# A change to a kernel

A Trainium2 kernel in raw Bass. Each change is traced through the code before it is run; then its result is given, and at the end why.

## The inputs

From the reference program:

~~~python
D_MODEL = 1024
BATCH = 1
SEQ = 256
DEPTH = 2
CONV_CH = D_MODEL // 2
CONV_KERNEL = 31
HEAD_DIM = 64
N_HEADS = (D_MODEL // 2) // HEAD_DIM
ATTN_WIDTH = N_HEADS * HEAD_DIM
MOBA_BLOCK = 256
MOBA_TOPK = 3
Q_CHUNK = 128
NUM_BUCKETS = 32
MAX_DISTANCE = 2048
D_FF = ((int(8 * D_MODEL / 3) + 255) // 256) * 256
FFN_CONV = 3
EPS = 1e-6
IN_WIDTH = 2 * CONV_CH + 3 * ATTN_WIDTH + 2 * D_MODEL
IN_SPLITS = (CONV_CH, 2 * CONV_CH, 2 * CONV_CH + ATTN_WIDTH, 2 * CONV_CH + 2 * ATTN_WIDTH,
             2 * CONV_CH + 3 * ATTN_WIDTH, 2 * CONV_CH + 3 * ATTN_WIDTH + D_MODEL)
kernel_name = "hybrid_conformer_moba_gated_trunk"
_drawn_inputs = setup_inputs
def setup_inputs(seed: int = 0) -> dict:
    key = jax.random.key(seed)
    ks = jax.random.split(key, 24)
    f32 = jnp.float32
    def nrm(k, shape, scale):
        return jax.random.normal(k, shape, f32) * scale
    L, D, C, A, F = DEPTH, D_MODEL, CONV_CH, ATTN_WIDTH, D_FF
    return {
        "x": nrm(ks[0], (BATCH, SEQ, D), 1.0),
        "c": nrm(ks[1], (BATCH, D), 1.0),
        "ada_w": nrm(ks[2], (L, D, 6 * D), 0.5 * D ** -0.5),
        "ada_b": nrm(ks[3], (L, 6 * D), 0.02),
        "norm1_g": 1.0 + nrm(ks[4], (L, D), 0.05),
        "w_in": nrm(ks[5], (L, D, IN_WIDTH), D ** -0.5),
        "conv_w": nrm(ks[6], (L, CONV_KERNEL, C), CONV_KERNEL ** -0.5),
        "conv_b": nrm(ks[7], (L, C), 0.02),
        "conv_ln_g": 1.0 + nrm(ks[8], (L, C), 0.05),
        "conv_ln_b": nrm(ks[9], (L, C), 0.02),
        "q_norm_g": 1.0 + nrm(ks[10], (L, HEAD_DIM), 0.05),
        "k_norm_g": 1.0 + nrm(ks[11], (L, HEAD_DIM), 0.05),
        "w_pa": nrm(ks[12], (L, C, D), C ** -0.5),
        "w_pb": nrm(ks[13], (L, A, D), A ** -0.5),
        "w_o": nrm(ks[14], (L, D, D), D ** -0.5),
        "norm2_g": 1.0 + nrm(ks[15], (L, D), 0.05),
        "w_up": nrm(ks[16], (L, D, 2 * F), D ** -0.5),
        "ffn_conv_w": nrm(ks[17], (L, FFN_CONV, 2 * F), FFN_CONV ** -0.5),
        "ffn_conv_b": nrm(ks[18], (L, 2 * F), 0.02),
        "w_down": nrm(ks[19], (L, F, D), F ** -0.5),
        "rel_bias": nrm(ks[20], (N_HEADS, NUM_BUCKETS), 0.5),
    }
def setup_inputs(seed=0):
    import zlib
    import numpy as np
    out = dict(_drawn_inputs(seed))
    spreads = {}
    factors = {'norm1_g': 5.975,
     'conv_b': 8.0,
     'conv_ln_g': 7.045,
     'conv_ln_b': 8.0,
     'q_norm_g': 8.0,
     'k_norm_g': 8.0,
     'ffn_conv_b': 7.095,
     'rel_bias': 2.958}
    for name, (base, spread) in spreads.items():
        noise = np.random.default_rng([zlib.crc32(name.encode()), seed]).standard_normal(out[name].shape)
        drawn = base * np.exp(spread * noise) if base else spread * noise
        out[name] = __import__('jax').numpy.asarray(drawn.astype(out[name].dtype))
    for name, factor in factors.items():
        out[name] = (out[name] * factor).astype(out[name].dtype)
    return out
~~~

## The kernel

This version passes the check below. Parts that the changes do not touch are left out, as marked.

~~~python
import math
from contextlib import ExitStack
import numpy as np
import concourse.bass as bass
from concourse import mybir
F32 = mybir.dt.float32
F32R = mybir.dt.float32r
BF16 = mybir.dt.bfloat16
ALU = mybir.AluOpType
ACT = mybir.ActivationFunctionType
AX = mybir.AxisListType
P = 128
D = 1024
T = 256
DEPTH = 2
CONV_CH = D // 2
TAPS = 31
HD = 64
HEADS = (D // 2) // HD
BUCKETS = 32
MAX_DISTANCE = 2048
D_FF = ((int(8 * D / 3) + 255) // 256) * 256
FTAPS = 3
EPS = 1e-6
KD = D // P
KC = CONV_CH // P
TT = T // P
PAIRS = D_FF // (2 * P)
KF = 2 * D_FF // P
CH = 2048
MASKED = -1.0e30
QKV = (0, 1, 4, 5, 6, 7)
CONV = (2, 3, 8, 9)
N_GATE = 10
N_PB = 18
N_PA = 20
N_WO = 22
N_FFN = 26
N_SPLIT = N_FFN + 3 * PAIRS
ADA_GROUPS = 6 * D // 512
ADA_FIRST = 4
# ... lines 42 to 47 stand in the diff
LOOKAHEAD = 2
def ada_group_after(n):
    g = ADA_FIRST + (n - ADA_AFTER) // 2
    if n >= ADA_AFTER and (n - ADA_AFTER) % 2 == 0 and g < ADA_GROUPS - ADA_LAST:
        return g
    return None
def stream_order():
    order = [("ada", a) for a in range(2 * ADA_FIRST)]
    order.insert(ADA_FIRST, ("split", 0))
    for n in range(N_SPLIT):
        if n > 0:
            order.append(("split", n))
        g = ada_group_after(n - LOOKAHEAD)
        if g is not None:
            order += [("ada", 2 * g), ("ada", 2 * g + 1)]
        if n - LOOKAHEAD == N_FFN - 1:
            order += [("ada", a) for a in range(2 * (ADA_GROUPS - ADA_LAST), 2 * ADA_GROUPS)]
# ... lines 65 to 67 left out
RAW_OF = {what: r for r, what in enumerate(ORDER)}
# ... lines 69 to 80 left out
V_FB = V_FW + FTAPS * KF
V_AB = V_FB + KF
NV = V_AB + 6 * KD
# ... lines 84 to 87 left out
CONV_OPS = [(tap, t) for half in (0, 2) for tap in range(TAPS) for t in (half, half + 1)]
CONV_FROM = 4
# ... lines 90 to 92 left out
def conv_share(n):
    at = n - CONV_FROM
    if not 0 <= at < len(CONV_SHARES):
        return []
    return range(sum(CONV_SHARES[:at]), sum(CONV_SHARES[:at + 1]))
assert sum(CONV_SHARES) == len(CONV_OPS)
def trunk(nc, stream, x_in, c_in, packs_in, rel_in, onehot_in, ident_in, out):
    ctx = ExitStack()
    with ctx:
        def sb(name, shape, dt=F32):
            return ctx.enter_context(nc.sbuf_tensor(name, shape, dt))
        def sem(name):
            return ctx.enter_context(nc.semaphore(name))
# ... lines 106 to 108 left out
        x = sb("x", [P, KD, T])
        h_hi = sb("h_hi", [P, KD, T], F32R)
        h_lo = sb("h_lo", [P, KD, T], F32R)
        work = sb("work", [P, KD, T])
# ... lines 113 to 119 stand in the diff
        lin = sb("lin", [P, KC, T])
        a_hi = sb("a_hi", [P, KC, T], F32R)
        a_lo = sb("a_lo", [P, KC, T], F32R)
# ... lines 123 to 129 stand in the diff
        probs = k_tok[:, :, 0:3 * P]
        pT = sb("pT", [P, 2, 3 * P])
        o_tok = q_tok
        u = gates[:, 0:4, :]
        f_hi = a_hi[:, :, :].rearrange("p (a b) t -> p a b t", a=2)
        f_lo = a_lo[:, :, :].rearrange("p (a b) t -> p a b t", a=2)
        packs = sb("packs", [P, DEPTH, NV])
        vec = sb("vec", [P, NV])
        mod = sb("mod", [P, 6 * KD])
# ... lines 139 to 145 stand in the diff
        neg_half = sb("neg_half", [P, 16])
        stat = sb("stat", [P, TT])
        rstd = sb("rstd", [P, TT])
        diag = sb("diag", [P, TT, P])
# ... lines 150 to 155 left out
        onehot = gates[0:BUCKETS + 1, 8:10, :].rearrange("p a t -> p (a t)")[:, 0:TABLE]
        table = gates[0:HEADS, 10:12, :].rearrange("p a t -> p (a t)")[:, 0:TABLE]
        table_dram = nc.dram_tensor("table_scratch", (HEADS, TABLE), F32, kind="Internal").ap()
        def bias_of(h, cols):
            whole = bias[:, h, :]
            return bass.AP(tensor=whole.tensor, offset=whole.offset + T - 1 - cols.start,
                           ap=[whole.ap[0], [-1, cols.stop - cols.start]])
        bank = [ctx.enter_context(nc.psum_tensor(f"bank{i}", [P, 512], F32)) for i in range(8)]
# ... lines 164 to 167 left out
        ada_used = sem("ada_used")
        row_ev = sem("row_ev")
        modt = sem("modt")
        mod_done = sem("mod_done")
# ... lines 172 to 190 left out
        cn_done = sem("cn_done")
# ... lines 192 to 224 left out
        u_conv = sem("u_conv")
        u_silu = sem("u_silu")
        f_done = sem("f_done")
# ... lines 228 to 233 stand in the diff
        table_mm = sem("table_mm")
        table_ev = sem("table_ev")
        table_out = sem("table_out")
# ... lines 237 to 239 left out
        def raw_need(L, r, uses_more=0):
            return L * (16 * USES[r % RAW_SLOTS]) + (16 * (r // RAW_SLOTS + 1) + 16 * uses_more)
        def wo_place(j, t):
            if (j, t) == (3, 1):
                return 5, slice(0, T)
            return (2 + j) % 4, slice(t * T, (t + 1) * T)
        block = ctx.enter_context(nc.Block())
        @block.sync
        def _(sp):
            def fetch(r_of_all, slot):
                sp.dma_start(raw[slot][:, :], stream[r_of_all, :, :]).then_inc(raw_full[slot], 16)
            def load(L, r):
# ... lines 252 to 259 left out
                else:
                    sp.wait_ge(ada_used, L * N_ADA + (n + 1))
                fetch(L * N_RAW + r, r % RAW_SLOTS)
            sp.dma_start(x[:, :, :], x_in).then_inc(ld_small[0], 16)
            sp.dma_start(cT[:, :], c_in).then_inc(ld_small[1], 16)
# ... lines 265 to 281 left out
        def _(pool):
            nc.gpsimd.memset(ones[:, :], 1.0)
# ... lines 284 to 286 left out
            nc.gpsimd.memset(cond[:, :, :], 0.0).then_inc(const_done, 1)
# ... lines 288 to 294 left out
            with pool.Fori(0, DEPTH) as L:
                pool.wait_ge(x_upd, L * (2 * KD) + KD)
                nc.gpsimd.tensor_copy(vec[:, :], packs[:, L, :]).then_inc(vec_done, 1)
# ... lines 298 to 309 left out
        def _(act):
            act.dma_start(ident[:, :], ident_in).then_inc(ld_small[3], 16)
            act.dma_start(rel[0:BUCKETS, :], rel_in).then_inc(ld_small[4], 16)
# ... lines 313 to 319 stand in the diff
                    r = RAW_OF[("split", n)]
                    act.wait_ge(raw_full[r % RAW_SLOTS], raw_need(L, r, it))
                    if n >= SPLIT_SLOTS:
# ... lines 323 to 337 stand in the diff
                        act.wait_ge(x_upd, L * (2 * KD) + (i * KD + c + 2))
                        nc.scalar.activation(work[:, c:c + 2, :], x[:, c:c + 2, :],
                                             ACT.Square).then_inc(sq_x, 1)
                def high_h(i, half):
                    act.wait_ge(gs_done, L * 4 + (2 + half if i == 0 else 4))
                    for c in range(4 * half, 4 * half + 4):
                        act.wait_ge(xn_done, L * 8 + i * 4 + c // 2 + 1)
                        shift = m_shift(i, c)
                        nc.scalar.activation(h_hi[:, c, :], work[:, c, :], ACT.Identity,
                                             bias=mod[:, shift:shift + 1],
# ... lines 348 to 363 stand in the diff
                def qk_squares(m):
                    act.wait_ge(used, L * N_SPLIT + QKV[2 * m + 1] + 1)
                    for tt in range(TT):
                        if m == 1:
                            act.wait_ge(qk_red, L * 2 * TT + tt + 1)
                        nc.scalar.activation(lin[:, 2 * tt:2 * tt + 2, :],
                                             bank[tt][:, :].rearrange("p (a t) -> p a t", a=2),
                                             ACT.Square).then_inc(qk_sq, 1)
                def qk_copy(m):
                    if m == 0:
                        act.wait_ge(gs_done, L * 4 + 1)
                    for b in range(2):
                        act.wait_ge(qk_tr, L * 4 + 2 * m + b + 1)
                        dst = (qT if m == 0 else kT)[:, 2 * b:2 * b + 2, :]
                        gain = qg8[:, 0:1] if m == 0 else vec[:, V_KG:V_KG + 1]
                        nc.scalar.activation(dst, bank[4 + b][:, :].rearrange("p (a t) -> p a t", a=2),
# ... lines 380 to 384 left out
                def gate_copy(j, func):
# ... lines 386 to 388 left out
                    nc.scalar.activation(gates[:, 2 * j:2 * j + 2, :],
# ... lines 390 to 411 left out
                def ln_squares():
                    act.wait_ge(cen_done, L + 1)
                    nc.scalar.activation(lin[:, :, :], acc[:, :, :], ACT.Square).then_inc(sq_ln, 1)
                def ln_tail():
                    act.wait_ge(cn_done, L + 1)
                    for t in range(KC):
                        nc.scalar.activation(lin[:, t, :], acc[:, t, :], ACT.Sigmoid,
                                             bias=vec[:, V_LB + t:V_LB + t + 1],
                                             scale=vec[:, V_LG + t:V_LG + t + 1]).then_inc(ln_sig, 1)
# ... lines 421 to 423 left out
                def gate_sigmoids():
                    for part in (gates[:, 0:KD, :], gates[:, KD:KD + 2, :]):
# ... lines 426 to 432 left out
                def m_high(i):
                    act.wait_ge(m_done, L * 4 + i + 1)
                    nc.scalar.activation(h_hi[:, 2 * i:2 * i + 2, :], gates[:, 2 * i:2 * i + 2, :],
                                         ACT.Copy).then_inc(m_hi_done, 1)
                for n in range(N_FFN):
# ... lines 438 to 453 left out
                    if n in (QKV[1], QKV[3]):
                        qk_squares(QKV.index(n) // 2)
                    if n == QKV[5]:
                        v_copy()
                    if n in (CONV[1], CONV[3]):
# ... lines 459 to 475 stand in the diff
                split(N_FFN + 3)
                def ffn(i, first, parity, opening=False):
                    for s in range(2):
# ... lines 479 to 481 left out
                        for t in range(2):
                            col = 2 * i + t + s * (KF // 2)
                            b = bank[2 * parity + s]
                            nc.scalar.activation(u[:, 2 * s + t, :], b[:, t * T:(t + 1) * T], ACT.Identity,
                                                 bias=at(V_FB, col), scale=at(V_FW + 2 * KF, col)).then_inc(u_ev, 1)
                    act.wait_ge(u_conv, L * 8 * PAIRS + i * 8 + 8)
                    nc.scalar.activation(u[:, 2:4, :], u[:, 2:4, :], ACT.Silu).then_inc(u_silu, 1)
                    act.wait_ge(f_done, L * PAIRS + i + 2)
                    nc.scalar.activation(f_hi[:, parity, :, :], u[:, 0:2, :], ACT.Copy).then_inc(f_hi_done, 1)
                def at(base, col):
                    if isinstance(col, int):
                        return vec[:, base + col:base + col + 1]
                    return vec[:, bass.ds(col + base, 1)]
# ... lines 495 to 510 left out
        def _(dve):
            dve.sem_inc(lo_done, RAW_SLOTS)
            dve.sem_inc(f_done, 1)
            dve.wait_ge(ld_small[4], 16)
            nc.vector.memset(rel[BUCKETS:BUCKETS + 1, :], MASKED).then_inc(rel_done, 1)
            dve.wait_ge(table_mm, 1)
            nc.vector.tensor_copy(table[:, :], bank[0][0:HEADS, 0:TABLE]).then_inc(table_ev, 1)
# ... lines 518 to 523 stand in the diff
                    r = RAW_OF[("split", n)]
                    dve.wait_ge(hi_done, L * N_SPLIT + it * RAW_SLOTS + n + 1)
                    nc.vector.tensor_tensor(w_lo[slot][:, :], raw[r % RAW_SLOTS][:, :],
                                            w_hi[slot][:, :].bitcast(F32), ALU.subtract).then_inc(lo_done, 1)
                def mean_square(i, width, b):
                    dve.wait_ge(stat_mm, L * 3 + i + 1)
                    nc.vector.tensor_scalar(stat[:, :], bank[b][:, 256:256 + TT], 1.0 / width, EPS,
                                            ALU.mult, ALU.add).then_inc(stat_ev, 1)
                def diagonal(i):
                    dve.wait_ge(rstd_done, L * 3 + i + 1)
                    for tt in range(TT):
                        last = nc.vector.tensor_scalar(diag[:, tt, :], ident[:, :], rstd[:, tt:tt + 1], None,
# ... lines 536 to 543 left out
                def norm_gain(i, half=None):
                    if i == 0:
                        sc, dst = mod[:, 8 * half + 4:8 * half + 8], slice(4 * half, 4 * half + 4)
                    else:
                        sc, dst = mod[:, M_SC2:M_SC2 + KD], slice(0, KD)
                    g = vec[:, (V_G2 if i else V_G1) + dst.start:(V_G2 if i else V_G1) + dst.stop]
                    nc.vector.scalar_tensor_tensor(gs[:, i, dst], sc, 1.0, g,
                                                   op0=ALU.add, op1=ALU.mult).then_inc(gs_done, 1)
                def low_h(i, half):
                    for c in range(4 * half, 4 * half + 5):
                        if c < 4 * half + 4:
                            shift = m_shift(i, c)
                            dve.wait_ge(hi_h, L * 16 + i * 8 + c + 1)
                            nc.vector.tensor_scalar(work[:, c, :], work[:, c, :], gs[:, i, c:c + 1],
                                                    mod[:, shift:shift + 1],
                                                    ALU.mult, ALU.add).then_inc(aff_h, 1)
                        if c > 4 * half:
                            dve.wait_ge(aff_h, L * 16 + i * 8 + c)
# ... lines 562 to 572 stand in the diff
                scale_x(0)
                dve.wait_ge(vec_done, L + 1)
                nc.vector.tensor_scalar(qg8[:, :], vec[:, V_QG:V_QG + 1], HD ** -0.5, None,
                                        ALU.mult).then_inc(gs_done, 1)
# ... lines 577 to 584 stand in the diff
                    dve.wait_ge(cg_sig, L * 2 + j + 1)
                    nc.vector.tensor_tensor(glu[:, 2 * j:2 * j + 2, TAPS - 1:],
                                            bank[CONV_BANKS[2 * j]][:, :].rearrange("p (a t) -> p a t", a=2),
                                            gates[:, 2 * j:2 * j + 2, :], ALU.mult).then_inc(glu_done, 1)
                def conv_steps(n):
                    for i in conv_share(n):
                        tap, t = CONV_OPS[i]
                        w = vec[:, V_CW + tap * KC + t:V_CW + tap * KC + t + 1]
                        src = glu[:, t, tap:tap + T]
                        if tap == 0:
                            dve.wait_ge(glu_done, L * 2 + t // 2 + 1)
                            nc.vector.tensor_scalar(acc[:, t, :], src, w, vec[:, V_CB + t:V_CB + t + 1],
                                                    ALU.mult, ALU.add).then_inc(conv, 1)
                        else:
                            dve.wait_ge(conv, L * len(CONV_OPS) + i - 1)
                            nc.vector.scalar_tensor_tensor(acc[:, t, :], src, w, acc[:, t, :],
                                                           op0=ALU.mult, op1=ALU.add).then_inc(conv, 1)
                def qk_sums(m):
                    for tt in range(TT):
                        dve.wait_ge(qk_sq, L * 2 * TT + m * TT + tt + 1)
                        nc.vector.reduce_sum(qk_stat[:, m, tt * HEADS:(tt + 1) * HEADS],
                                             lin[:, 2 * tt:2 * tt + 2, :].rearrange("p a (h d) -> p (a h) d", d=HD),
                                             AX.X).then_inc(qk_red, 1)
                    dve.wait_ge(qk_red, L * 2 * TT + (m + 1) * TT)
                    nc.vector.tensor_scalar(qk_stat[:, m, :], qk_stat[:, m, :], 1.0 / HD, EPS,
                                            ALU.mult, ALU.add).then_inc(qk_mean, 1)
                def qk_scale(m):
                    dve.wait_ge(qk_pow, L * 2 + m + 1)
                    for tt in range(TT):
                        dst = (q_tok if m == 0 else k_tok)[:, tt, :]
                        r = qk_rstd[:, m, tt * HEADS:(tt + 1) * HEADS]
                        nc.vector.tensor_tensor(dst.rearrange("p (h d) -> p h d", d=HD),
# ... lines 617 to 619 left out
                def scores(t):
# ... lines 621 to 625 left out
                    nc.vector.tensor_tensor(probs[:, t % 2, 0:P], bank[4][:, 0:P],
                                            bias_of(t, slice(P, T)), ALU.add)
                    nc.vector.tensor_tensor(probs[:, t % 2, P:3 * P], bank[4][:, P:3 * P],
                                            bias_of(t, slice(0, T)), ALU.add).then_inc(s_ev, 1)
                    dve.wait_ge(s_ev, L * HEADS + t + 1)
                    nc.vector.reduce_max(row_max[:, t, 0:1], probs[:, t % 2, 0:P], AX.X)
                    nc.vector.reduce_max(row_max[:, t, 1:2], probs[:, t % 2, P:3 * P], AX.X).then_inc(max_raw, 1)
# ... lines 633 to 638 left out
                def centre():
                    dve.wait_ge(mean_mm, L + 1)
                    nc.vector.scalar_tensor_tensor(
                        acc[:, :, :], bank[6][:, 0:T].unsqueeze(1).broadcast_to((P, KC, T)),
                        -1.0 / CONV_CH, acc[:, :, :], op0=ALU.mult, op1=ALU.add).then_inc(cen_done, 1)
                def ln_tail():
                    dve.wait_ge(bcast, L * 3 + 2)
                    nc.vector.tensor_tensor(acc[:, :, :], acc[:, :, :],
                                            bank[6][:, 0:T].unsqueeze(1).broadcast_to((P, KC, T)),
                                            ALU.mult).then_inc(cn_done, 1)
                def ln_silu():
                    for t in range(KC + 2):
                        if t < KC:
                            dve.wait_ge(ln_sig, L * KC + t + 1)
                            nc.vector.tensor_scalar(acc[:, t, :], acc[:, t, :], vec[:, V_LG + t:V_LG + t + 1],
                                                    vec[:, V_LB + t:V_LB + t + 1],
                                                    ALU.mult, ALU.add).then_inc(ln_aff, 1)
# ... lines 656 to 660 left out
                        if 1 <= t <= KC:
                            dve.wait_ge(ln_aff, L * KC + t)
                            nc.vector.tensor_tensor(acc[:, t - 1, :], acc[:, t - 1, :], lin[:, t - 1, :],
                                                    ALU.mult).then_inc(a_done, 1)
                def merge_b(j):
# ... lines 666 to 668 left out
                    for b in range(2):
                        ready(N_PB + j, 2 * b + 1, j)
                        g = gates[:, KD + 4 * j + 2 * b:KD + 4 * j + 2 * b + 2, :]
# ... lines 672 to 678 left out
                def merge_a(j):
                    def product(b):
                        i = 2 * j + b
                        ready(N_PA + j, 2 * b + 1, 2 + j)
                        g = gates[:, 2 * i:2 * i + 2, :]
                        nc.vector.tensor_tensor(g, bank[(2 + i) % 4][:, :].rearrange("p (a t) -> p a t", a=2),
                                                g, ALU.mult).then_inc(pa_ev, 1)
                    def total(b):
                        i = 2 * j + b
                        g, other = gates[:, 2 * i:2 * i + 2, :], gates[:, KD + 2 * i:KD + 2 * i + 2, :]
                        dve.wait_ge(pa_ev, L * 4 + i + 1)
                        nc.vector.tensor_tensor(g, g, other, ALU.add).then_inc(m_done, 1)
                    def low(b):
                        i = 2 * j + b
                        dve.wait_ge(m_hi_done, L * 4 + i + 1)
                        nc.vector.tensor_tensor(h_lo[:, 2 * i:2 * i + 2, :], gates[:, 2 * i:2 * i + 2, :],
# ... lines 695 to 709 left out
                def residual(c, src, gate):
                    nc.vector.scalar_tensor_tensor(x[:, c, :], src, mod[:, gate + c:gate + c + 1], x[:, c, :],
                                                   op0=ALU.mult, op1=ALU.add).then_inc(x_upd, 1)
                for n in range(N_FFN):
# ... lines 714 to 721 stand in the diff
                        ln_tail()
                    if n == N_WO - 1:
                        merge_a(1)
                    split(n + LOOKAHEAD)
                    if n - 1 in (QKV[1], QKV[3]):
                        qk_scale(QKV.index(n - 1) // 2)
                    if n - 1 in (CONV[1], CONV[3]):
                        glu_half(CONV.index(n - 1) // 2)
# ... lines 730 to 734 left out
                    if n in (QKV[1], QKV[3]):
                        qk_sums(QKV.index(n) // 2)
# ... lines 737 to 741 left out
                        ln_silu()
                        merge_b(1)
                    if n == N_PA:
# ... lines 745 to 751 stand in the diff
                            if n < N_FFN - 1 or t == 1:
                                dve.wait_ge(used, L * N_SPLIT + n + 1)
                            else:
                                dve.wait_ge(bank_mm, L * 8 + 5)
                            b, cols = wo_place(n - N_WO, t)
                            residual(c, bank[b][:, cols], M_GA1)
                mean_square(2, D, 4)
                diagonal(2)
                scale_x(1)
# ... lines 761 to 767 stand in the diff
                        return vec[:, base + col:base + col + 1]
                    return vec[:, bass.ds(col + base, 1)]
                def ffn(i, parity):
                    done = 0
                    for tap in (1, 0):
                        back = 2 - tap
                        for s in range(2):
                            for t in range(2):
# ... lines 776 to 780 left out
                                dst = u[:, 2 * s + t, back:T]
                                nc.vector.scalar_tensor_tensor(
                                    dst, bank[2 * parity + s][:, t * T:(t + 1) * T - back],
                                    at(V_FW + tap * KF, col), dst,
                                    op0=ALU.mult, op1=ALU.add).then_inc(u_conv, 1)
# ... lines 786 to 810 left out
        def _(pe):
            pe.wait_ge(ld_small[5], 16)
            pe.wait_ge(rel_done, 1)
            nc.tensor.matmul(bank[0][0:HEADS, 0:TABLE], rel[:, :], onehot[:, :], start=True,
# ... lines 815 to 820 stand in the diff
                                     skip_group_check=not check)
                    nc.tensor.matmul(dst, hi_slot[:, cols], a_lo_, start=False, stop=False,
                                     skip_group_check=not check)
                    return nc.tensor.matmul(dst, lo_slot[:, cols], a_hi_, start=False, stop=last,
                                            skip_group_check=not check)
                def chunk(n, banks, a_hi_, a_lo_, ks, each=None, early=False, between=None):
# ... lines 827 to 829 left out
                    for t in range(width // P):
                        for k in range(ks):
# ... lines 832 to 834 left out
                            last = three(bank[banks[t // 2]][:, (t % 2) * T:(t % 2 + 1) * T], w_lo[slot],
                                         w_hi[slot], slice(col, col + P), a_hi_[:, k, :], a_lo_[:, k, :],
# ... lines 837 to 839 left out
                        if t == 1 and between:
                            between()
                    last.then_inc(used, 1)
                def chunk_by_k(n, banks, a_hi_, a_lo_, ks, each):
# ... lines 844 to 846 left out
                    for k in range(ks):
                        each(k)
                        for t in range(width // P):
                            col = k * width + t * P
                            last = three(bank[banks[t // 2]][:, (t % 2) * T:(t % 2 + 1) * T], w_lo[slot],
                                         w_hi[slot], slice(col, col + P), a_hi_[:, k, :], a_lo_[:, k, :],
# ... lines 853 to 856 left out
                def wo_last(n):
                    slot = n % SPLIT_SLOTS
                    pe.wait_ge(lo_done, L * N_SPLIT + n + 1 + RAW_SLOTS)
                    for t in range(2):
                        b, cols = wo_place(n - N_WO, t)
                        for k in range(KD):
                            col = k * 2 * P + t * P
                            last = three(bank[b][:, cols], w_lo[slot], w_hi[slot], slice(col, col + P),
                                         h_hi[:, k, :], h_lo[:, k, :], k == 0, k == KD - 1)
                        last.then_inc((bank_mm, used)[t], 1)
                def token_chunk(n, m, half, between=None):
                    slot = n % SPLIT_SLOTS
                    pe.wait_ge(lo_done, L * N_SPLIT + n + 1 + RAW_SLOTS)
                    b = (0, 0, 2)[m]
                    for kk in range(4):
                        k = 4 * half + kk
                        if kk == 2 and between:
                            between()
                        if m == 0:
                            pe.wait_ge(lo_h, L * 16 + k + 1)
                        w = slice(kk * 512, (kk + 1) * 512)
                        for tt in range(TT):
                            tok = slice(tt * P, (tt + 1) * P)
                            dst = bank[b + tt][:, :]
                            nc.tensor.matmul(dst, h_hi[:, k, tok], w_hi[slot][:, w], start=(k == 0), stop=False)
                            nc.tensor.matmul(dst, h_lo[:, k, tok], w_hi[slot][:, w], start=False, stop=False)
# ... lines 883 to 909 stand in the diff
                        if i == 1:
                            pe.wait_ge(sq_ln, L + 1)
                        else:
                            pe.wait_ge(sq_x, L * 8 + (i // 2) * 4 + c // 2 + 1)
                        for tt in range(TT):
                            last = nc.tensor.matmul(bank[b][:, 256 + tt:257 + tt], src[:, c, tt * P:(tt + 1) * P],
                                                    ones[:, 0:1], start=(c == 0 and tt == 0), stop=(c == tiles - 1),
                                                    skip_group_check=True)
                    last.then_inc(stat_mm, 1)
                def spread(i, b):
                    pe.wait_ge(diag_done, L * 3 + i + 1)
                    for tt in range(TT):
                        last = nc.tensor.matmul(bank[b][:, tt * P:(tt + 1) * P], ones[:, :], diag[:, tt, :],
                                                start=True, stop=True)
                    last.then_inc(bcast, 1)
                def transposes(src, sem_):
                    for b in range(2):
                        for a in range(2):
                            for tt in range(TT):
                                cc = 2 * b + a
                                last = nc.tensor.transpose(bank[4 + b][:, a * T + tt * P:a * T + (tt + 1) * P],
                                                           src[:, tt, cc * P:(cc + 1) * P], ident[:, :])
                        last.then_inc(sem_, 1)
                def attend(t):
                    if t < HEADS:
                        if t >= 1:
                            pe.wait_ge(s_ev, L * HEADS + t)
                        part = slice((t % 2) * HD, (t % 2 + 1) * HD)
# ... lines 938 to 941 left out
                    if t >= 1:
                        if t >= 2:
# ... lines 944 to 946 left out
                            cols = slice(hh * HD, (hh + 1) * HD)
                            nc.tensor.matmul(bank[5][:, 3 * P:3 * P + HD], p_of[:, 0:P], v_tok[:, 0, cols],
                                             start=True, stop=True)
                            nc.tensor.matmul(bank[5][:, 3 * P + HD:4 * P], p_of[:, P:2 * P], v_tok[:, 0, cols],
                                             start=True, stop=False)
                            last = nc.tensor.matmul(bank[5][:, 3 * P + HD:4 * P], p_of[:, 2 * P:3 * P],
                                                    v_tok[:, 1, cols], start=False, stop=True)
                        if t <= HEADS:
                            pe.wait_ge(exp_done, L * HEADS + t)
                            for i in range(3):
                                last = nc.tensor.transpose(bank[5][:, i * P:(i + 1) * P],
# ... lines 958 to 971 stand in the diff
                        if n == QKV[2]:
# ... lines 973 to 979 stand in the diff
                        chunk(n, [CONV_BANKS[CONV.index(n)]], h_hi, h_lo, KD)
                    elif n < N_PB:
                        j = n - N_GATE
                        if j < 2:
                            pe.wait_ge(v_ev, L * TT + TT)
                        elif j < 4:
# ... lines 986 to 989 left out
                    elif n < N_PA:
# ... lines 991 to 993 left out
                        chunk(n, [(2 + 2 * j) % 4, (3 + 2 * j) % 4], o_hi, o_lo, KC, early=True,
                              between=(lambda: sum_squares(1, lin, KC, 6)) if j == 0 else None)
                    elif n < N_WO:
# ... lines 997 to 1004 left out
                    else:
# ... lines 1006 to 1011 left out
                        elif j < 3:
                            chunk(n, [(2 + j) % 4], h_hi, h_lo, KD)
                        else:
# ... lines 1015 to 1024 stand in the diff
                    if n == 6:
                        pe.wait_ge(qk_norm, L * 2 * TT + 2 * TT)
                        pe.wait_ge(qk_ev, L * 4 + 2)
# ... lines 1028 to 1034 left out
                    if n == 17:
# ... lines 1036 to 1038 left out
                        for t in range(KC):
                            last = nc.tensor.matmul(bank[6][:, 0:T], ones[:, :], acc[:, t, :], start=(t == 0),
                                                    stop=(t == KC - 1))
                        last.then_inc(mean_mm, 1)
# ... lines 1043 to 1054 stand in the diff
                    pe.wait_ge(lo_done, L * N_SPLIT + n + (1 + RAW_SLOTS))
                    pe.wait_ge(f_lo_done, L * PAIRS + i + 1)
                    for o in range(KD):
                        for kk in range(2):
                            col = kk * D + o * P
                            last = three(bank[4 + o // 2][:, (o % 2) * T:(o % 2 + 1) * T], w_lo[slot], w_hi[slot],
                                         slice(col, col + P), f_hi[:, parity, kk, :], f_lo[:, parity, kk, :],
                                         False, False, check=False)
                        if by_bank and o % 2 == 1 and o < KD - 1:
                            last.then_inc(bank_mm, 1)
# ... lines 1065 to 1071 stand in the diff
                    for j in range(2):
                        i = it * 2 + (1 + j)
                        parity = (1 + j) % 2
                        base = N_FFN + 2 + 3 * j
                        for s in range(2):
# ... lines 1077 to 1080 left out
                            for t in range(2):
                                for k in range(KD):
                                    col = k * 2 * P + t * P
                                    last = three(bank[2 * parity + s][:, t * T:(t + 1) * T], w_lo[slot], w_hi[slot],
                                                 slice(col, col + P), h_hi[:, k, :], h_lo[:, k, :],
# ... lines 1086 to 1089 left out
def _stream(w):
    chunks = []
    def tall(m, rows, cols):
        b = m[rows, cols]
        return b.reshape(b.shape[0] // P, P, b.shape[1]).transpose(1, 0, 2).reshape(P, CH)
    every = slice(None)
    for l in range(DEPTH):
        w_in = w["w_in"][l]
        for kind, n in ORDER:
            if kind == "ada":
                g, half = divmod(n, 2)
                at = ADA_COLUMNS[g] * 512
                c = tall(w["ada_w"][l], slice(half * 512, half * 512 + 512), slice(at, at + 512))
            elif n in QKV:
                m, half = divmod(QKV.index(n), 2)
                at = 2 * CONV_CH + m * 512
                c = tall(w_in, slice(half * 512, half * 512 + 512), slice(at, at + 512))
            elif n in CONV:
                j, gate = divmod(CONV.index(n), 2)
                at = gate * CONV_CH + j * 256
                c = tall(w_in, every, slice(at, at + 256))
            elif n < N_PB:
                at = 2 * CONV_CH + 3 * HEADS * HD + (n - N_GATE) * 256
                c = tall(w_in, every, slice(at, at + 256))
            elif n < N_WO:
                name = "w_pb" if n < N_PA else "w_pa"
                j = (n - N_PB) % 2
                c = tall(w[name][l], every, slice(j * 512, j * 512 + 512))
            elif n < N_FFN:
                at = (n - N_WO) * 256
                c = tall(w["w_o"][l], every, slice(at, at + 256))
            else:
# ... lines 1122 to 1124 left out
                elif n == N_SPLIT - 1:
# ... lines 1126 to 1129 left out
                if what < 2:
                    at = what * D_FF + i * 256
                    c = tall(w["w_up"][l], every, slice(at, at + 256))
                else:
                    c = tall(w["w_down"][l], slice(i * 256, i * 256 + 256), every)
            chunks.append(c)
    return np.stack(chunks)
def _packs(w):
    out = np.empty((P, DEPTH, NV), np.float32)
    def put(l, at, v):
        cols = v.reshape(-1, P).T
        out[:, l, at:at + cols.shape[1]] = cols
    for l in range(DEPTH):
# ... lines 1143 to 1152 left out
        for g, cols in enumerate(ADA_COLUMNS):
            put(l, V_AB + 4 * g, w["ada_b"][l][cols * 512:cols * 512 + 512])
    return out
def _onehot():
    hot = np.zeros((BUCKETS + 1, TABLE), np.float32)
    exact = BUCKETS // 2
    for i in range(TABLE):
# ... lines 1160 to 1162 left out
        elif dist < exact:
# ... lines 1164 to 1169 left out
def kernel(**inputs):
# ... lines 1171 to 1173 left out
    arrays = {
# ... lines 1175 to 1180 left out
        "ident": np.eye(P, dtype=np.float32),
# ... lines 1182 to 1189 left out
~~~

## The check

Each version is built for the chip and then run in the instruction-level simulator with its race detector on. The run must end, and the outputs must be finite and agree with the reference within bounds. A version can fail by a data race, a semaphore race, a deadlock, NaN or inf, wrong values, a read of memory that it has not written, or a refusal by the build. The simulator fills memory that was never written with NaN and refuses most reads of bytes that still belong to an earlier tile. The race detector takes semaphore waits and drains, with what follows from them, as order. Queue order serves between TensorE's matmuls and transposes, except in the row-tile case below; on another engine it does not order a compute instruction's write after an earlier compute instruction's read, whatever the distance. It also counts as data races, when nothing orders them, two engines on one PSUM bank and 32-partition quadrant, reads included; two matmuls from different row tiles of one tiling mode into one bank and quadrant; and two Pool instructions in which different Q7 cores both read or both write the same 16 partitions, the cores being counted from each operand's start partition. A wait on an engine's compute instruction covers its earlier compute instructions. Most reads of SBUF or PSUM bytes last written under another tensor's name are refused, padding included.

## Change 1, to the kernel above

~~~diff
--- before.py
+++ after.py
@@ -42,6 +42,11 @@
 ADA_LAST = 2
 ADA_AFTER = 7
 N_ADA = 2 * ADA_GROUPS
+BATCHES = ((0, 1), (2, 3), tuple(range(ADA_FIRST, ADA_GROUPS - ADA_LAST)),
+           tuple(range(ADA_GROUPS - ADA_LAST, ADA_GROUPS)))
+N_BATCH = len(BATCHES)
+MOST = max(len(batch) for batch in BATCHES)
+BATCH_OF = {g: i for i, batch in enumerate(BATCHES) for g in batch}
 ADA_COLUMNS = (0, 2, 1, 3) + tuple(range(ADA_FIRST, ADA_GROUPS))
 RAW_SLOTS = 6
 SPLIT_SLOTS = 3
@@ -113,7 +118,7 @@
         q_tok = work[:, 0:4, :].rearrange("p (a b) t -> p a (b t)", a=TT)
         k_tok = work[:, 4:8, :].rearrange("p (a b) t -> p a (b t)", a=TT)
         gates = sb("gates", [P, 2 * KD, T])
-        ada_rows_a = gates[:, 0:8, :].rearrange("p (a b) t -> p a (b t)", a=ADA_FIRST)
+        ada_rows_a = gates[:, 0:4, :].rearrange("p (a b) t -> p a (b t)", a=2)
         ada_rows_b = sb("ada_rows_b", [P, 512])
         glu = sb("glu", [P, KC, TAPS - 1 + T])
         acc = sb("acc", [P, KC, T])
@@ -123,7 +128,6 @@
         o_hi = sb("o_hi", [P, KC, T], F32R)
         o_lo = sb("o_lo", [P, KC, T], F32R)
         v_tok = sb("v_tok", [P, TT, 512])
-        ada_rows_c = lin[:, 0:2, :].rearrange("p a t -> p (a t)")
         qT = sb("qT", [P, KC, T])
         kT = sb("kT", [P, KC, T])
         bias = sb("bias", [P, HEADS, T])
@@ -139,7 +143,8 @@
         gs = sb("gs", [P, 2, KD])
         qg8 = sb("qg8", [P, 1])
         cT = sb("cT", [P, KD])
-        cond = sb("cond", [P, KD, 32])
+        cond = sb("cond", [P, KD, MOST - 1 + 32])
+        sel = sb("sel", [P, MOST])
         ident = sb("ident", [P, P])
         ones = sb("ones", [P, P])
         zeros = sb("zeros", [P, 512], BF16)
@@ -228,6 +233,7 @@
         f_hi_done = sem("f_hi_done")
         f_lo_done = sem("f_lo_done")
         ld_small = [sem(f"ld_small{i}") for i in range(6)]
+        sel_done = sem("sel_done")
         const_done = sem("const_done")
         cond_done = sem("cond_done")
         rel_done = sem("rel_done")
@@ -313,7 +319,7 @@
             act.dma_start(onehot[:, :], onehot_in).then_inc(ld_small[5], 16)
             act.wait_ge(ld_small[1], 16)
             act.wait_ge(const_done, 1)
-            nc.scalar.activation(cond[:, :, 0], cT[:, :], ACT.Silu).then_inc(cond_done, 1)
+            nc.scalar.activation(cond[:, :, MOST - 1], cT[:, :], ACT.Silu).then_inc(cond_done, 1)
             with act.Fori(0, DEPTH) as L:
                 def split(n, it=0):
                     slot = n % SPLIT_SLOTS
@@ -323,15 +329,12 @@
                         act.wait_ge(used, L * N_SPLIT + it * RAW_SLOTS + (n + 1 - SPLIT_SLOTS))
                     nc.scalar.activation(w_hi[slot][:, :], raw[r % RAW_SLOTS][:, :],
                                          ACT.Copy).then_inc(hi_done, 1)
-                def rows(g):
-                    act.wait_ge(ada_used, L * N_ADA + 2 * (g + 1))
-                    if g < ADA_FIRST:
-                        dst, src = ada_rows_a[:, g, :], bank[g]
-                    elif g < ADA_GROUPS - 1:
-                        act.wait_ge(modt, L * ADA_GROUPS + g)
-                        dst, src = ada_rows_b[:, :], bank[7]
-                    else:
-                        dst, src = ada_rows_c, bank[6]
+                def rows(i):
+                    act.wait_ge(ada_used, L * N_ADA + 2 * (BATCHES[i][-1] + 1))
+                    if i >= 2:
+                        act.wait_ge(modt, L * N_BATCH + i)
+                    dst, src = ((ada_rows_a[:, 0, :], bank[2]), (ada_rows_a[:, 1, :], bank[3]),
+                                (ada_rows_b[:, :], bank[7]), (ada_rows_b[:, :], bank[7]))[i]
                     nc.scalar.activation(dst, src[:, :], ACT.Copy).then_inc(row_ev, 1)
                 def squares(i):
                     for c in range(0, KD, 2):
@@ -348,16 +351,15 @@
                                              scale=gs[:, i, c:c + 1]).then_inc(hi_h, 1)
                 squares(0)
                 split(0)
-                for g in range(ADA_FIRST):
-                    rows(g)
-                    if g == 1:
-                        high_h(0, 0)
+                rows(0)
+                high_h(0, 0)
+                rows(1)
                 split(1)
                 high_h(0, 1)
                 def conv_gate(j):
                     act.wait_ge(used, L * N_SPLIT + CONV[2 * j + 1] + 1)
                     if j == 0:
-                        act.wait_ge(modt, L * ADA_GROUPS + ADA_FIRST)
+                        act.wait_ge(modt, L * N_BATCH + 2)
                     nc.scalar.activation(gates[:, 2 * j:2 * j + 2, :],
                                          bank[CONV_BANKS[2 * j + 1]][:, :].rearrange("p (a t) -> p a t", a=2),
                                          ACT.Sigmoid).then_inc(cg_sig, 1)
@@ -459,17 +461,15 @@
                         conv_gate(CONV.index(n) // 2)
                     if N_GATE <= n < N_PB:
                         gate_copy(n - N_GATE, ACT.Copy if n < 15 else ACT.Sigmoid)
-                    g = ada_group_after(n)
-                    if g is not None:
-                        rows(g)
+                    if ada_group_after(n) == BATCHES[2][-1]:
+                        rows(2)
                     if 1 <= turn <= HEADS + 1:
                         attend(turn)
                     if N_PA <= n < N_WO:
                         m_high(2 * (n - N_PA))
                         m_high(2 * (n - N_PA) + 1)
                 squares(1)
-                rows(ADA_GROUPS - 2)
-                rows(ADA_GROUPS - 1)
+                rows(3)
                 high_h(1, 0)
                 high_h(1, 1)
                 split(N_FFN + 2)
@@ -518,6 +518,8 @@
             dve.wait_ge(ld_small[0], 16)
             dve.sem_inc(x_upd, KD)
             dve.wait_ge(ld_small[3], 16)
+            nc.vector.reduce_sum(sel[:, :], ident[:, :].rearrange("p (k i) -> p i k", i=32)[:, 0:MOST, :],
+                                 AX.X).then_inc(sel_done, 1)
             with dve.Fori(0, DEPTH) as L:
                 def split(n, it=0):
                     slot = n % SPLIT_SLOTS
@@ -562,11 +564,14 @@
                             nc.vector.tensor_tensor(h_lo[:, c - 1, :], work[:, c - 1, :],
                                                     h_hi[:, c - 1, :].bitcast(F32),
                                                     ALU.subtract).then_inc(lo_h, 1)
-                def mod_columns(g, count, src):
-                    dve.wait_ge(modt, L * ADA_GROUPS + g + count)
-                    cols = slice(4 * g, 4 * (g + count))
-                    ada_b = vec[:, V_AB + cols.start:V_AB + cols.stop]
-                    nc.vector.tensor_tensor(mod[:, cols], src, ada_b, ALU.add).then_inc(mod_done, count)
+                def mod_columns(i, src):
+                    dve.wait_ge(modt, L * N_BATCH + i + 1)
+                    count = len(BATCHES[i])
+                    at = 4 * BATCHES[i][0]
+                    def by_group(columns):
+                        return columns[:, at:at + 4 * count].rearrange("p (g q) -> p g q", q=4)
+                    nc.vector.tensor_tensor(by_group(mod), src.rearrange("p (q g) -> p g q", q=4),
+                                            by_group(vec[:, V_AB:V_AB + 6 * KD]), ALU.add).then_inc(mod_done, 1)
                 mean_square(0, D, 4)
                 diagonal(0)
                 split(0)
@@ -577,8 +582,8 @@
                 for half in range(2):
                     if half == 1:
                         split(1)
-                    mod_columns(2 * half, 2, bank[6][:, 8 * half:8 * half + 8])
-                    dve.wait_ge(mod_done, L * ADA_GROUPS + 2 * half + 2)
+                    mod_columns(half, bank[6][:, 8 * half:8 * half + 8])
+                    dve.wait_ge(mod_done, L * N_BATCH + half + 1)
                     norm_gain(0, half)
                     low_h(0, half)
                 def glu_half(j):
@@ -714,8 +719,8 @@
                     turn = n - N_ATTEND
                     if 0 <= turn - 1 < HEADS:
                         scores(turn - 1)
-                    if n >= 2 and ada_group_after(n - 2) is not None:
-                        mod_columns(ada_group_after(n - 2), 1, bank[7][:, 0:4])
+                    if ada_group_after(n - 2) == BATCHES[2][-1]:
+                        mod_columns(2, bank[7][:, 0:4 * len(BATCHES[2])])
                     if n == 18:
                         centre()
                     if n == 19:
@@ -745,7 +750,7 @@
                         merge_a(0)
                     if N_WO <= n < N_FFN:
                         if n == N_WO:
-                            dve.wait_ge(mod_done, L * ADA_GROUPS + ADA_GROUPS - ADA_LAST)
+                            dve.wait_ge(mod_done, L * N_BATCH + 3)
                             norm_gain(1)
                         for t in range(2):
                             c = 2 * (n - N_WO) + t
@@ -761,7 +766,7 @@
                 low_h(1, 0)
                 low_h(1, 1)
                 split(N_FFN + 2)
-                mod_columns(ADA_GROUPS - ADA_LAST, ADA_LAST, bank[5][:, 0:4 * ADA_LAST])
+                mod_columns(3, bank[5][:, 0:4 * ADA_LAST])
                 split(N_FFN + 3)
                 def at(base, col):
                     if isinstance(col, int):
@@ -815,6 +820,7 @@
                              stop=True).then_inc(table_mm, 1)
             pe.wait_ge(table_ev, 1)
             pe.wait_ge(cond_done, 1)
+            pe.wait_ge(sel_done, 1)
             with pe.Fori(0, DEPTH) as L:
                 def three(dst, lo_slot, hi_slot, cols, a_hi_, a_lo_, first, last, check=True):
                     nc.tensor.matmul(dst, hi_slot[:, cols], a_hi_, start=first, stop=False,
@@ -883,27 +889,28 @@
                             last = nc.tensor.matmul(dst, h_hi[:, k, tok], w_lo[slot][:, w], start=False,
                                                     stop=(k == KD - 1))
                     last.then_inc(used, 1)
-                def ada_rows(g, b):
+                def ada_rows(g):
+                    batch = BATCHES[BATCH_OF[g]]
+                    i = batch.index(g)
+                    b = (2, 3, 7, 7)[BATCH_OF[g]]
                     for half in range(2):
                         r = RAW_OF[("ada", 2 * g + half)]
                         pe.wait_ge(raw_full[r % RAW_SLOTS], raw_need(L, r))
                         for kk in range(4):
-                            last = nc.tensor.matmul(bank[b][32 * kk:32 * kk + 32, :], cond[:, 4 * half + kk, :],
+                            last = nc.tensor.matmul(bank[b][32 * kk:32 * kk + 32, :],
+                                                    cond[:, 4 * half + kk, MOST - 1 - i:MOST + 31 - i],
                                                     raw[r % RAW_SLOTS][:, kk * 512:(kk + 1) * 512],
-                                                    start=(half == 0), stop=(half == 1))
+                                                    start=(i == 0 and half == 0),
+                                                    stop=(g == batch[-1] and half == 1), skip_group_check=True)
                         last.then_inc(ada_used, 1)
-                def turn_rows(g):
-                    pe.wait_ge(row_ev, L * ADA_GROUPS + g + 1)
-                    if g < ADA_FIRST:
-                        rows, dst = ada_rows_a[:, g, :], bank[6][:, 4 * g:4 * g + 4]
-                    elif g < ADA_GROUPS - ADA_LAST:
-                        rows, dst = ada_rows_b, bank[7][:, 0:4]
-                    else:
-                        at = 4 * (g - ADA_GROUPS + ADA_LAST)
-                        rows, dst = (ada_rows_b if at == 0 else ada_rows_c), bank[5][:, at:at + 4]
+                def turn_rows(i):
+                    pe.wait_ge(row_ev, L * N_BATCH + i + 1)
+                    count = len(BATCHES[i])
+                    rows, dst = ((ada_rows_a[:, 0, :], bank[6][:, 0:8]), (ada_rows_a[:, 1, :], bank[6][:, 8:16]),
+                                 (ada_rows_b, bank[7]), (ada_rows_b, bank[5]))[i]
                     for q in range(4):
-                        last = nc.tensor.matmul(dst[:, q:q + 1], rows[:, q * P:(q + 1) * P], ones[:, 0:1],
-                                                start=True, stop=True)
+                        last = nc.tensor.matmul(dst[:, q * count:(q + 1) * count], rows[:, q * P:(q + 1) * P],
+                                                sel[:, 0:count], start=True, stop=True)
                     last.then_inc(modt, 1)
                 def sum_squares(i, src, tiles, b):
                     for c in range(tiles):
@@ -958,14 +965,12 @@
                                                            probs[:, (t - 1) % 2, i * P:(i + 1) * P], ident[:, :])
                         last.then_inc(pt_mm, 1)
                 sum_squares(0, work, KD, 4)
-                ada_rows(0, 0)
+                ada_rows(0)
                 spread(0, 4)
-                ada_rows(1, 1)
+                ada_rows(1)
                 turn_rows(0)
-                turn_rows(1)
-                ada_rows(2, 2)
-                ada_rows(3, 3)
-                turn_rows(2)
+                ada_rows(2)
+                ada_rows(3)
                 for n in range(N_FFN):
                     if n in QKV:
                         m, half = divmod(QKV.index(n), 2)
@@ -973,7 +978,7 @@
                             pe.wait_ge(qk_norm, L * 2 * TT + TT)
                         if n == QKV[4]:
                             pe.wait_ge(glu_done, L * 2 + 1)
-                        token_chunk(n, m, half, between=(lambda: turn_rows(3)) if n == 0 else None)
+                        token_chunk(n, m, half, between=(lambda: turn_rows(1)) if n == 0 else None)
                     elif n in CONV:
                         if n == CONV[2]:
                             pe.wait_ge(qk_norm, L * 2 * TT + 2 * TT)
@@ -1015,10 +1020,11 @@
                             wo_last(n)
                     g = ada_group_after(n)
                     if g is not None:
-                        pe.wait_ge(mod_done, L * ADA_GROUPS + g)
-                        ada_rows(g, 7)
-                    elif n >= 1 and ada_group_after(n - 1) is not None:
-                        turn_rows(ada_group_after(n - 1))
+                        if g == BATCHES[2][0]:
+                            pe.wait_ge(row_ev, L * N_BATCH + 2)
+                        ada_rows(g)
+                    elif ada_group_after(n - 1) == BATCHES[2][-1]:
+                        turn_rows(2)
                     if n == 3:
                         pe.wait_ge(qk_norm, L * 2 * TT + TT)
                         transposes(q_tok, qk_tr)
@@ -1043,12 +1049,11 @@
                     if n == 18:
                         spread(1, 6)
                 sum_squares(2, work, KD, 4)
-                ada_rows(ADA_GROUPS - 2, 7)
+                pe.wait_ge(mod_done, L * N_BATCH + 3)
+                ada_rows(BATCHES[3][0])
                 spread(2, 4)
-                pe.wait_ge(cn_done, L + 1)
-                ada_rows(ADA_GROUPS - 1, 6)
-                turn_rows(ADA_GROUPS - 2)
-                turn_rows(ADA_GROUPS - 1)
+                ada_rows(BATCHES[3][1])
+                turn_rows(3)
                 def up_ready(k):
                     pe.wait_ge(lo_h, L * 16 + 8 + k + 1)
                 def down(n, slot, i, parity, by_bank=False):
@@ -1065,7 +1070,7 @@
                     last.then_inc(used, 1)
                 chunk_by_k(N_FFN, [0], h_hi, h_lo, KD, up_ready)
                 chunk(N_FFN + 1, [1], h_hi, h_lo, KD)
-                pe.wait_ge(mod_done, L * ADA_GROUPS + ADA_GROUPS)
+                pe.wait_ge(mod_done, (L + 1) * N_BATCH)
                 for b in range(4, 8):
                     nc.tensor.matmul(bank[b][:, :], zeros[:, 0:P], zeros[:, :], start=True, stop=True)
                 with pe.Fori(0, (PAIRS - 1) // 2) as it:
~~~

### Trace

1. The diff, in order.
   - Constants: BATCHES (0,1), (2,3), (4..9), (10,11); N_BATCH 4, MOST 6.
   - `ada_rows_a` shrinks to gates[:,0:4,:]; `ada_rows_c` (in lin) goes.
   - cond widens to 37 columns; sel [P,6] and semaphore sel_done are new.
   - ACT: silu goes to cond column 5; rows(i) runs per batch from banks 2, 3, 7, 7; the conv_gate wait becomes modt 4L+2; rows(2) follows n=17; rows(3) replaces two calls.
   - DVE: sel is reduced from ident; mod_columns(i) reads regrouped columns of banks 6, 6, 7, 5; mod_done counts batches.
   - PE: ada_rows accumulates shifted rows; turn_rows multiplies by sel; the per-group mod_done waits and the cn_done wait go, and new row_ev and mod_done waits appear.

2. Constants. ADA_GROUPS is 6·1024/512 = 12. With ADA_AFTER 7, `ada_group_after` gives n=7→4, 9→5, 11→6, 13→7, 15→8, 17→9 and None elsewhere, n=-2 and -1 included. `== BATCHES[2][-1]` is therefore true once per layer: ACT at n=17, PE at n=18, DVE at n=19.

3. Arithmetic of the shift. The slice `MOST - 1 - i:MOST + 31 - i` is 5-i to 37-i: 32 columns, inside 37 for i=0..5, with column 5 at position i. Output row 32kk+i holds group i's part, and the other rows receive zero. For i=0 and half=0 each of the four kk starts its own quadrant; on trn2 the Trainium skill's PSUM page has a starting matmul clear the bits of the bank by written quadrants only, so kk=1 leaves kk=0's sums alone. Later groups add zeros to row 0. All 128 rows are written, so rows() reads no stale row.

4. sel. ident viewed as `p (k i) -> p i k` is [P,32,4]; 0:6 reduced over k gives 1 where p%32 equals i. turn_rows puts group g, piece q in column q·count+g. mod_columns reads `p (q g) -> p g q` and writes mod[4·first+4g+q]. Shapes are [P,2,4], [P,2,4], [P,6,4], [P,2,4]; mod ranges are 0:8, 8:16, 16:40, 40:48. These agree with the old 4g placement. Each instruction has one PSUM input, which VectorE may take.

5. First writers. cond is memset over its whole extent by Pool; ACT waits const_done before column 5; PE waits cond_done. sel is written after `dve.wait_ge(ld_small[3], 16)`, and PE waits sel_done before the loop. Both operands are fp32 in SBUF. Growth is 160+24 bytes per partition, less than 1 KiB even with padding.

6. Start of layer, banks 2 and 3. Could PE overwrite FFN data of layer 0 still being read? sum_squares(0) waits sq_x for every c; those squares wait x_upd, which follows the last down product, which needed f_lo_done and so the finished reads of u and banks 0 to 3. Closed. The same chain orders ACT's write of gates[:,0:4,:] after the old reads of u. onehot and table sit in gates 8:12, outside.

7. Bank 6 is the suspicious place: mod_columns(0) reads bank 6[:,0:8] on DVE, and turn_rows(1) writes bank 6[:,8:16] with no mod_done wait of its own. Can they collide? turn_rows(1) waits row_ev 4L+2. ACT's second copy, rows(1), stands after `high_h(0, 0)`, which waits gs_done 4L+2. DVE gives that second increment in norm_gain(0,0), after `dve.wait_ge(mod_done, L * N_BATCH + half + 1)`, hence after the read is complete. Ordered transitively; closed.

8. Deadlock at the same place. PE: ada_rows(0), spread, ada_rows(1), turn_rows(0) on row_ev 4L+1; ACT rows(0) needs ada_used 24L+4, already issued. DVE gets modt 4L+1 and gives gs_done; high_h(0,0) runs; low_h(0,0) gives lo_h for k=0..3. PE issues ada_rows(2) and (3), giving ada_used 24L+8 for rows(1). Chunk 0 reaches kk=2 and turns batch 1. DVE's split(1) needs hi_done from ACT's split(1), which follows rows(1) and does not depend on turn_rows(1). mod_columns(1) then gets modt 4L+2. Raw slots: r=6 and 7 reuse slots of ada halves 0 and 1, used long before. No cycle.

9. Reuse after that. Chunk 1 needs lo_h for k=4..7, which follow mod_columns(1), so bank 6 is free before n=17. Chunk 2 comes after turn_rows(1) waited row_ev 4L+2, so ACT's reads of banks 2 and 3 are finished whatever CONV_BANKS holds. conv_gate(0) overwrites gates[:,0:2] after modt 4L+2, so both turns have read ada_rows_a.

10. Batch 2 stays open in bank 7 from n=7 to n=17. Does anything else write bank 7? The printed users are banks 0–3 for chunks, 4 and 5 for attention, 6 for the norm. CONV_BANKS and the gate banks are left out; the old code's ACT copies and column turns already occupied bank 7 across these n. ACT reads only after ada_used 24L+20; turn_rows(2) waits row_ev 4L+3; the read by mod_columns(2) waits modt 4L+3.

11. Removed PE waits on mod_done g: they kept a new group off bank 7 while DVE read columns there. No DVE read of bank 7 now happens between n=7 and n=19. They also held PE behind DVE incidentally; printed neighbours keep their own waits (s_ev, exp_done, qk_norm, glu_done, v_ev), while the gate and merge waits are among left-out lines.

12. ada_rows_b. rows(2) waits modt 4L+2, covering last layer's turn_rows(3), whose count was 4L. rows(3) waits modt 4L+3, covering turn_rows(2). Both precede overwriting.

13. Batch 3. PE waits mod_done 4L+3 before ada_rows(10) starts bank 7 anew, so DVE's read of bank 7 is over. The removed cn_done wait served bank 6, no longer an ada destination. turn_rows(3) writes bank 5[:,0:8], where DVE read wo_place (3,1): rows(3) follows squares(1), which waits x_upd for all chunks, and row_ev carries it. The zeroing of banks 4 to 7 waits mod_done 4(L+1), after the last DVE read of bank 5.

14. mod readers: norm_gain(1) and the ga1 residuals wait mod_done 4L+3 at N_WO. Every mod_done, modt and row_ev wait that the diff shows counts four per layer: 4, then 8.

15. Weighing: no printed fault. The riskiest new access is turn_rows(1) into bank 6 beside mod_columns(0), closed by high_h(0, 0) standing before rows(1). What remains open is an incidental order that left-out lines might have drawn from removed waits. The forecast is a pass.

Verdict before the run: it passes the check (chance of passing: 85 in 100).

### Result

The version passed the check.

## Why change 1 passed

A near version failed with a data race:

~~~text
PsumBankConflict: PSUM bank conflict (core 0): Activation READ(bank1) and the earlier PE WRITE(bank1) both use PSUM bank 1, partitions 0-31, and nothing orders them: the earlier instruction is PE instruction #67 and engine Activation is only synchronized with PE instructions through #55.
Prior Instruction I-3111 :  PE Matmult out=[dt.float32@bank1_set:[[512, 128], [1, 512]]] in=[dt.float32r@w_lo0_set+512:[[2048, 128], [1, 512]], dt.float32r@h_hi_set+384:[[2048, 128], [1, 128]]] start_tensor_calc=False stop_tensor_calc=False tile_size=(128, 128) tile_position=(0, 0) 
[cut]
~~~

From that version to this one:

~~~diff
--- before.py
+++ after.py
@@ -334,5 +334,5 @@
                     if i >= 2:
                         act.wait_ge(modt, L * N_BATCH + i)
-                    dst, src = ((ada_rows_a[:, 0, :], bank[0]), (ada_rows_a[:, 1, :], bank[1]),
+                    dst, src = ((ada_rows_a[:, 0, :], bank[2]), (ada_rows_a[:, 1, :], bank[3]),
                                 (ada_rows_b[:, :], bank[7]), (ada_rows_b[:, :], bank[7]))[i]
                     nc.scalar.activation(dst, src[:, :], ACT.Copy).then_inc(row_ev, 1)
@@ -893,5 +893,5 @@
                     batch = BATCHES[BATCH_OF[g]]
                     i = batch.index(g)
-                    b = (0, 1, 7, 7)[BATCH_OF[g]]
+                    b = (2, 3, 7, 7)[BATCH_OF[g]]
                     for half in range(2):
                         r = RAW_OF[("ada", 2 * g + half)]
~~~

Every batch row copied by ACT must have been read out before PE writes that bank again. The tightest place is batch 1. PE turns batch 1 only through `between=(lambda: turn_rows(1)) if n == 0 else None`, which `token_chunk` calls at `kk == 2`. Its `row_ev` wait of 4L+2 therefore stands after the matmuls of kk 0 and 1 in chunk 0, which write `b = (0, 0, 2)[m]`, that is banks 0 and 1.

In the near version batch 1 lay in bank 1. Nothing ordered those matmuls against ACT's `rows(1)` copy. The message fits: the PE write has `w_lo0_set+512` (kk=1) and `h_hi_set+384` (k=1, tt=1), bank 1. Batch 0 in bank 0 was safe, because `turn_rows(0)` waits 4L+1 before `ada_rows(2)`.

The tuple `(2, 3, 7, 7)` and the matching `bank[2]`, `bank[3]` put the rows in banks that chunk 0 does not touch. All later PE work follows the 4L+2 wait.

The rule, two engines on one bank and quadrant need an order, is in the message, and the Trainium skill's PSUM page gives it as a hardware error. Neither version was run on a chip.

The trace in hindsight. The forecast was right. Step 9 decided it: "Chunk 2 comes after turn_rows(1) waited row_ev 4L+2" closes the reuse of banks 2 and 3. It does not add that chunk 0 writes banks 0 and 1 ahead of that wait, which is where the near version failed; step 15 names bank 6 as riskiest instead. Steps 6, 10 and 11 rested on left-out lines (the f_lo_done chain, CONV_BANKS, the gate and merge waits). The pass settles, for the simulator, the doubt of step 15 about an incidental order lost with the removed mod_done waits.

To carry over. When a wait is deferred into the middle of a later matmul group, list the PSUM banks that this group's earlier matmuls write and check that none is still being read by another engine.
